# A change to a kernel

A Trainium2 kernel in Tile. Each change is traced through the code before it is run; then its result is given, and at the end why.

## The inputs

From the reference program:

~~~python
D_MODEL = 1024
BATCH = 1
SEQ = 512
DEPTH = 1
GRID_W = 64
CTX_LEN = 256
N_MOD = 6
EPS = 1e-6
NEG_INF = -1e30
D_MIX = D_MODEL
NA_HEAD_DIM = 64
D_NA = D_MIX // 2
NA_HEADS = D_NA // NA_HEAD_DIM
NA_WIN_H = 8
NA_WIN_W = 16
RPB_H = 2 * NA_WIN_H - 1
RPB_W = 2 * NA_WIN_W - 1
D_HY = D_MIX // 4
HY_ORDER = 2
HY_SHORT = 3
HY_EMB = 33
HY_FILT = 64
HY_FAST_DECAY = 0.3
HY_SLOW_DECAY = 1.5
HY_TARGET = 1e-2
D_CF = D_MIX - D_NA - D_HY
CF_KERNEL = 31
D_IN = 3 * D_NA + (HY_ORDER + 1) * D_HY + 2 * D_CF
N_EXPERTS = 16
EC_CAPACITY = 2
EXPERT_FF = 2 * D_MODEL
kernel_name = 'hybrid_na_hyena_conformer_ecmoe_dit'
~~~

The reference program's inputs, by name, type and shape:

~~~text
x: float32 [1, 512, 1024]
c: float32 [1, 1024]
ctx: float32 [1, 256, 1024]
c_ctx: float32 [1024]
w_mod: float32 [1, 1024, 6144]
b_mod: float32 [1, 6144]
norm1_g: float32 [1, 1024]
norm2_g: float32 [1, 1024]
w_in: float32 [1, 1024, 2816]
na_rpb: float32 [1, 8, 15, 31]
hy_short_w: float32 [1, 3, 768]
hy_short_b: float32 [1, 768]
hy_filt_w1: float32 [1, 33, 64]
hy_filt_b1: float32 [1, 64]
hy_filt_freq: float32 [1, 64]
hy_filt_w2: float32 [1, 64, 64]
hy_filt_b2: float32 [1, 64]
hy_filt_w3: float32 [1, 64, 1024]
hy_bias_d: float32 [1, 2, 256]
cf_dw_w: float32 [1, 31, 256]
cf_dw_b: float32 [1, 256]
cf_ln_g: float32 [1, 256]
cf_ln_b: float32 [1, 256]
w_out: float32 [1, 1024, 1024]
router_w: float32 [1, 1024, 16]
expert_w1: float32 [1, 16, 1024, 2048]
expert_w3: float32 [1, 16, 1024, 2048]
expert_w2: float32 [1, 16, 2048, 1024]
final_norm_g: float32 [1024]
~~~

## The kernel

This version passes the check below. Parts that the changes do not touch are left out, as marked.

~~~python
import math
from collections import deque
from contextlib import ExitStack
import concourse.bass as bass
import concourse.tile as tile
from concourse import mybir
from concourse._compat import with_exitstack
FT = mybir.dt.float32
FR = mybir.dt.float32r
I32 = mybir.dt.int32
U32 = mybir.dt.uint32
AF = mybir.ActivationFunctionType
OP = mybir.AluOpType
AX = mybir.AxisListType
PSUM = bass.MemoryType.PSUM
D = 1024
S = 512
NCTX = 256
E = 16
CAP = 64
FF = 2048
EPS = 1e-6
NU = 21
RPBW = 63
P1 = {}
_n = 0
for _name, _w in (("c", 8), ("cc", 8), ("n1", 8), ("n2", 8), ("sw", 18), ("sb", 6), ("cw", 62), ("cb", 2),
                  ("lg", 2), ("lb", 2), ("rw", 128), ("fw1", 64), ("fw2", 128), ("fb", 3)):
    P1[_name] = slice(_n, _n + _w)
    _n += _w
P1N = _n
C1 = {}
_n = 0
for _name, _w in (("id", 128), ("mask", 96)):
    C1[_name] = slice(_n, _n + _w)
    _n += _w
C1N = _n
KB = [0, 8, 24, 32]
TYPE = [0, 1, 1, 2]
OFF = [15, 7, -1]
@with_exitstack
def hybrid_kernel(ctx: ExitStack, tc: tile.TileContext, a, out: bass.AP):
    nc = tc.nc
    small = ctx.enter_context(tc.tile_pool(name="small", bufs=1))
    big = ctx.enter_context(tc.tile_pool(name="big", bufs=NU))
    work = ctx.enter_context(tc.tile_pool(name="work", bufs=9))
    psum = ctx.enter_context(tc.tile_pool(name="psum", bufs=2, space=PSUM))
    used = [0]
    ready = {}
    limit = [12]
    def U(name, dt=FT):
        used[0] += 1
        assert used[0] <= NU, name
        return big.tile([128, 2048], dt, name=name, tag="U")
    loads = deque()
    def pump(keep=0):
        while loads and loads[0] is not None and used[0] < NU - keep and len(ready) < limit[0]:
            loads.popleft()()
    def free(k=1, keep=0):
        used[0] -= k
        pump(keep)
    def free_only(k=1):
        used[0] -= k
    def psA(name="psA"):
        return psum.tile([128, 512], FT, name=name, tag="A", bufs=4)
    def psT(name="psT"):
        return psum.tile([128, 512], FT, name=name, tag="T", bufs=2)
    def psY(name="psY"):
        return psum.tile([128, 512], FT, name=name, tag="Y", bufs=2)
    def W(name="w", dt=FT):
        return work.tile([128, 514], dt, name=name, tag="w")[:, 0:512]
    mm = nc.tensor.matmul
    alt = [0]
    def copy(out_, in_):
        alt[0] ^= 1
        if alt[0]:
            nc.scalar.activation(out_, in_, AF.Copy)
        else:
            nc.vector.tensor_copy(out_, in_)
    p1 = small.tile([128, P1N], FT, name="p1")
    nc.scalar.dma_start(p1, a["p1"])
    c1 = small.tile([128, C1N], FT, name="c1")
    nc.scalar.dma_start(c1, a["c1"])
    ident = c1[:, C1["id"]]
    bmod = small.tile([32, 512], FT, name="bmod", tag="s2")
    nc.scalar.dma_start(bmod, a["bmod"])
    eps = small.tile([128, 1], FT, name="eps")
    nc.vector.memset(eps, EPS)
    ones = small.tile([128, 128], FT, name="ones")
    nc.vector.memset(ones, 1.0 / 256.0)
    g1bc = small.tile([128, D], FT, name="g1bc")
    A1 = small.tile([128, 2, 8], FT, name="A1")
    B1 = small.tile([128, 2, 8], FT, name="B1")
    A2 = small.tile([128, 8], FT, name="A2")
    B2 = small.tile([128, 8], FT, name="B2")
    rwA = small.tile([128, 8, 32], FT, name="rwA")
    nc.vector.memset(rwA, 0.0)
    rsum = small.tile([128, 16], FT, name="rsum")
# ... lines 99 to 102 left out
    rwB = small.tile([128, 16], FT, name="rwB")
    def small_t(name, n, dt=FT, bufs=4):
        return work.tile([128, n], dt, name=name, tag=name, bufs=bufs)
    def rsqrt_mean(dst, ss, n):
        v = small_t("rv", n)
        t = small_t("rt", n)
        y = small_t("ry", n, I32)
        nc.vector.tensor_scalar(v, ss, 1.0 / D, EPS, op0=OP.mult, op1=OP.add)
        nc.vector.tensor_scalar(y, v.bitcast(I32), -0.5, 1597463007.0, op0=OP.mult, op1=OP.add)
        nc.vector.tensor_scalar(v, v, -0.5, None, op0=OP.mult)
        yf = y.bitcast(FT)
        for i in range(3):
            if n == 1:
                nc.vector.scalar_tensor_tensor(t, yf, v, yf, op0=OP.mult, op1=OP.mult)
            else:
                nc.vector.tensor_mul(t, yf, yf)
                nc.vector.tensor_mul(t, t, v)
            nc.vector.scalar_tensor_tensor(dst if i == 2 else yf, t, 1.5, yf, op0=OP.add, op1=OP.mult)
    x = a["x"].rearrange("(b p) d -> p b d", p=128)
    def load(key, src, view=lambda t: t):
        def go():
            t = U("ld")
            nc.sync.dma_start(view(t), src)
            ready[key] = t
        loads.append(go)
    def take(key):
        while key not in ready:
            assert loads and used[0] < NU, key
            go = loads.popleft()
            if go is not None:
                go()
        return ready.pop(key)
    def load_x(tag, i):
        def go():
            t = U("ld")
            nc.sync.dma_start(t.rearrange("p (b d) -> p b d", b=2), x[:, 2 * i:2 * i + 2])
            ready[tag, i] = t
        loads.append(go)
    v512 = lambda t: t.rearrange("p (k n) -> p k n", n=512)
    def load_dz():
        t = U("ld")
        nc.sync.dma_start(t[0:33, 1024:1536], a["zt"])
        nc.sync.dma_start(t[0:1, 1536:2048], a["drow"])
        nc.sync.dma_start(t[:, :1024].rearrange("p (j n) -> p j n", n=256),
                          a["decay"].rearrange("(j p) n -> p j n", p=128))
        ready["dz"] = t
    loads.append(load_dz)
    load_x("x", 0)
    def load_w3():
        t = U("ld")
        nc.sync.dma_start(t[0:64, :1024], a["fw3"])
        nc.sync.dma_start(t[64:128, :1024], a["fw3"])
        ready["fw3"] = t
    loads.append(load_w3)
    load_x("x", 1)
    def load_wm(g, k):
        c0 = 512 * ADA_C0[g]
        if g < 2:
            load(("wm", g, k), a["w_mod"][k * 128:(k + 1) * 128, c0:c0 + 2048])
        else:
            load(("wm", g, k), a["w_mod"][k * 256:(k + 1) * 256, c0:c0 + 1024].rearrange("(k p) n -> p k n", p=128),
                 lambda t: t.rearrange("p (k n) -> p k n", n=1024))
    ADA_C0 = [0, 4, 8, 10]
    def load_win(c, u):
        n, c0 = CH[c]
        w_in = a["w_in"][:, c0:c0 + n]
        kk = 2048 // n
        load(("win", c, u), w_in[u * kk * 128:(u + 1) * kk * 128].rearrange("(k p) n -> p k n", p=128),
             lambda t: t.rearrange("p (k n) -> p k n", n=n))
    CH = {"cf": (512, 2304), "hy0": (512, 1536), "hy1": (256, 2048), "q": (512, 0), "k": (512, 512), "v": (512, 1024)}
    for k in range(8):
        load_wm(0, k)
        if k == 3:
            load("dft", a["dft"].rearrange("(j p) f -> p j f", p=128), v512)
    load_win("cf", 0)
    load_win("cf", 1)
    load_wm(1, 0)
    load_win("hy1", 0)
    for k in range(1, 8):
# ... lines 182 to 184 left out
        if k == 5:
            load("wf", a["wf"].rearrange("(j p) m f -> p j (m f)", p=128), lambda t: t.rearrange("p (j n) -> p j n", n=1024))
    load_win("hy0", 1)
    load("wi", a["wi"].rearrange("(j p) m t -> p j (m t)", p=128), v512)
    for k in range(4):
        load_wm(2, k)
    load("ctx", a["ctx"].rearrange("(j p) d -> p j d", p=128), lambda t: t.rearrange("p (k n) -> p k n", n=1024))
    for c in "qvk":
        if c != "q":
            loads.append(None)
        load_win(c, 0)
        load_win(c, 1)
    loads.append(None)
    for u in (1, 0):
        for n in range(2):
            load(("wo", n, u), a["w_out"][u * 512:(u + 1) * 512, n * 512:(n + 1) * 512].rearrange("(k p) n -> p k n", p=128),
                 v512)
            if u and not n:
                load_x("xr", 0)
                load_x("xr", 1)
    for e in range(E):
        for k in range(8):
            load(("w1", e, k), a["w1"][e, k * 128:(k + 1) * 128, :])
            load(("w3", e, k), a["w3"][e, k * 128:(k + 1) * 128, :])
        if e == 0:
            for k in range(4):
                load_wm(3, k)
        for j in range(8):
            load(("w2", e, j), a["w2"][e, j * 256:(j + 1) * 256].rearrange("(k p) n -> p k n", p=128),
                 lambda t: t.rearrange("p (k n) -> p k n", n=1024))
    def norm_rows(src, n, dst, ss, name):
        for i in range(n):
            nc.scalar.activation(dst[i], src[i], AF.Square, accum_out=ss[:, i:i + 1])
        rs = small.tile([128, n], FT, name=name)
        rsqrt_mean(rs, ss[:, :n], n)
        for i in range(n):
            nc.vector.tensor_scalar(dst[i], src[i], rs[:, i:i + 1], None, op0=OP.mult)
    xa = [take(("x", 0)), take(("x", 1))]
    ss = small.tile([128, 4], FT, name="ssx")
    xn = [U("xn0"), U("xn1")]
    pump(8)
    half = lambda t, i: t[:, i * D:(i + 1) * D]
    norm_rows([half(xa[b // 2], b % 2) for b in range(4)], 4, [half(xn[b // 2], b % 2) for b in range(4)], ss, "rsx")
    free_only(2)
    hr = [U("hr0"), U("hr1")]
    def transpose_rows(src, n, dst, ncol):
        for i in range(n):
            for k4 in range(2):
                p = psT("pT")
                for k in range(4):
                    nc.tensor.transpose(p[:, k * 128:(k + 1) * 128],
                                        src[i][:, (4 * k4 + k) * 128:(4 * k4 + k + 1) * 128], ident)
                copy(dst(k4, i), p.rearrange("p (k n) -> p k n", n=128) if n == 2 else
                     p.rearrange("p (k r c) -> p k r c", r=2, c=64))
    transpose_rows([half(xn[b // 2], b % 2) for b in range(4)], 4,
                   lambda k4, b: v512(hr[k4]).rearrange("p k (c r) -> p k r c", r=8)[:, :, 2 * b:2 * b + 2], 512)
    free_only(2)
    sc2 = small.tile([128, 2, 8], FT, name="sc2")
    nc.scalar.activation(sc2.rearrange("p v k -> p (v k)"), p1[:, 0:16], AF.Silu)
    SC = small.tile([128, 8, 32], FT, name="SC")
# ... lines 245 to 250 left out
    TWO_PI = 2 * math.pi
    C_HI = 6.28125
    C_MID = float(int((TWO_PI - C_HI) * 2 ** 21)) / 2 ** 21
    C_LO = TWO_PI - C_HI - C_MID
    MAGIC = 12582912.0
    def filt_layer(dst, w, rhs, b):
        m = dst.shape[0]
        ps = psA("pF")
# ... lines 259 to 302 left out
    K = []
# ... lines 304 to 317 left out
    def adaln(g):
        ncol, c0 = ADA[g]
        ps = psY("pM")
# ... lines 321 to 339 left out
        def bcast(dst, i, m):
            q = psY("pB")
            for j, r in enumerate(i):
                mm(q[m * j:m * j + m], ident[pr, r:r + 1].to_broadcast([32 * ncol, m]), row[pr], start=True, stop=True)
            copy(dst, q)
# ... lines 345 to 351 left out
        mT = work.tile([128, 4, 8], FT, name="mT", tag="mT", bufs=2)
# ... lines 353 to 355 left out
        def ab(dst, j, v, gain):
            d = dst.rearrange("p (j b) -> p j b", j=2)
            if gain is None:
                nc.vector.tensor_copy(d, m4[:, j:j + 2, v])
            else:
                nc.vector.scalar_tensor_tensor(d, m4[:, j:j + 2, v], 1.0, gain.rearrange("p (j b) -> p j b", j=2),
                                               op0=OP.add, op1=OP.mult)
# ... lines 363 to 370 left out
        else:
# ... lines 372 to 377 left out
            nc.vector.tensor_scalar(rwB, q[:, 0:16], -1.0, None, op0=OP.mult)
        yield
    ADA_KEEP = [6, 5, 5, 3]
    ADA = [(4, 0), (4, 4), (2, 8), (2, 10)]
    sm, df = filt_out()
    for _ in adaln(0):
        pass
    def modulate_split(src, n, v, name):
        nu = (8 * n) // 2048
        hi = [U(name + "h", FR) for _ in range(nu)]
        lo = [U(name + "l", FR) for _ in range(nu)]
        per = 2048 // n
        at = lambda t, k: t[k // per].rearrange("p (k n) -> p k n", n=n)[:, k % per]
        for k in range(8):
            nc.vector.tensor_scalar(src(k), src(k), A1[:, v, k:k + 1], B1[:, v, k:k + 1], op0=OP.mult, op1=OP.add)
            nc.scalar.activation(at(hi, k), src(k), AF.Copy)
            nc.vector.tensor_sub(at(lo, k), src(k), at(hi, k).bitcast(FT))
        return (lambda k: at(hi, k)), (lambda k: at(lo, k))
    hh, hl = modulate_split(lambda k: v512(hr[k // 4])[:, k % 4], 512, 0, "h")
    free_only(2)
    spectrum(sm, df)
    pump(6)
    def split(raw, keep):
        hi = U("wh", FR)
        lo = U("wl", FR)
        for i in range(4):
            s = slice(i * 512, (i + 1) * 512)
            nc.scalar.activation(hi[:, s], raw[:, s], AF.Copy)
            nc.gpsimd.tensor_sub(lo[:, s], raw[:, s], hi[:, s].bitcast(FT))
        free(1, keep)
        return hi, lo
    def mm3(ps, l, r, start, stop):
        mm(ps, l[0], r[0], start=start, stop=False)
        mm(ps, l[0], r[1], start=False, stop=False)
        mm(ps, l[1], r[0], start=False, stop=stop)
    mixh, mixl = {}, {}
    def mix_alloc(i):
        mixh[i] = U(f"mixh{i}", FR)
        mixl[i] = U(f"mixl{i}", FR)
    def mix_store(i, k, src):
        h = v512(mixh[i])[:, k]
        nc.scalar.activation(h, src, AF.Copy)
        nc.vector.tensor_sub(v512(mixl[i])[:, k], src, h.bitcast(FT))
    glu = U("glu")
    ycv = U("ycv")
    glt = [glu[:, i * 1024:i * 1024 + 542] for i in range(2)]
    yc = [v512(ycv)[:, i] for i in range(2)]
    tr = lambda t: t.rearrange("p (r c) -> p c r", r=8)
    cr = lambda t: t.rearrange("p (c r) -> p c r", r=8)
    for i in range(2):
        nc.vector.memset(glt[i][:, 0:15], 0.0)
        nc.vector.memset(glt[i][:, 527:542], 0.0)
    cw = p1[:, P1["cw"]].rearrange("p (i k) -> p i k", i=2)
    sig = {}
    def evac_cf(m, ps):
        if m >= 2:
            sig[m - 2] = W("sig")
            nc.scalar.activation(sig[m - 2], ps, AF.Sigmoid)
        else:
            nc.vector.tensor_mul(tr(glt[m][:, 15:527]), cr(ps), cr(sig[m]))
    def conv_cf():
        for i in range(2):
            nc.vector.tensor_scalar(yc[i], glt[i][:, 0:512], cw[:, i, 0:1],
                                    p1[:, P1["cb"].start + i:P1["cb"].start + i + 1], op0=OP.mult, op1=OP.add)
            for j in range(1, 31):
                nc.vector.scalar_tensor_tensor(yc[i], glt[i][:, j:j + 512], cw[:, i, j:j + 1], yc[i],
                                               op0=OP.mult, op1=OP.add)
                if j % 2 == 0:
                    yield
    def ln_cf():
        ps = psY("pL")
# ... lines 449 to 451 left out
        for i in range(2):
            nc.vector.tensor_sub(yc[i], yc[i], ps)
            sq.append(W("sq"))
            nc.scalar.activation(sq[i], yc[i], AF.Square)
        yield
        ps = psY("pL")
        for i in range(2):
# ... lines 459 to 461 left out
        nc.scalar.activation(sd, ps, AF.Sqrt, bias=eps)
# ... lines 463 to 473 left out
    def evac_hy(i, ps):
# ... lines 475 to 478 left out
        u = work.tile([128, 514], FT, name="u", tag="w")
# ... lines 480 to 487 left out
    def hyena():
# ... lines 489 to 492 left out
        for o in range(2):
# ... lines 494 to 511 left out
            Y = U("Y")
# ... lines 513 to 548 left out
    HALF = [slice(0, 64), slice(64, 128)]
    def evac_q(m, ps):
        if m % 2 == 0:
            Q.append(U("Q", FR))
        for s in range(2):
            r, o = HALF[s], HALF[1 - s]
            c = slice((2 * (m % 2) + s) * 512, (2 * (m % 2) + s + 1) * 512)
            nc.scalar.activation(Q[-1][r, c], ps[r], AF.Copy, scale=-0.125)
            nc.vector.scalar_tensor_tensor(Q[-1][o, c], ps[r], -0.125, Q[-1][r, c].bitcast(FT), op0=OP.mult, op1=OP.subtract)
    def dup_k(hi, lo, ps):
        for s in range(2):
            r, o = HALF[s], HALF[1 - s]
            nc.scalar.activation(hi[s][r], ps[r], AF.Copy)
            nc.scalar.activation(hi[s][o], ps[r], AF.Copy)
            nc.vector.tensor_sub(lo[r], ps[r], hi[s][r].bitcast(FT))
    def evac_k(m, ps):
        t = KK[m]
        dup_k([t[:, 0:512], t[:, 512:1024]], t[:, 1024:1536], ps)
    def evac_v(b, ps):
        if b == 0:
            kv["v"] = U("v")
        copy(v512(kv["v"])[:, b], ps)
    PKEEP = [11]
    PK = [2, 4, 2, 1]
    def project(c, ntile, evac, order=None, ctx_part=None, keep=0):
        n, _ = CH[c]
# ... lines 575 to 577 left out
        parts = []
# ... lines 579 to 603 left out
    def drive(main, *bg):
        bg = [b for b in bg if b is not None]
        for _ in main:
            for b in list(bg):
                if next(b, "end") == "end":
                    bg.remove(b)
        return bg
    def finish(*gens):
        for g in gens:
            for _ in g:
                pass
# ... lines 615 to 623 left out
    def ctx_prep():
# ... lines 625 to 628 left out
        ssc = small.tile([128, 2], FT, name="ssc")
# ... lines 630 to 642 left out
    finish(ctxp, hyg)
    def ctx_k(parts):
        ch, cl = kv["hc"]
        KK.extend([U("KK", FR) for _ in range(4)])
        kv["kcl"] = U("kcl", FR)[:, 0:1024].rearrange("p (m n) -> p m n", n=256)
        for m2 in range(2):
            ps = psA("pC").rearrange("p (m n) -> p m n", n=256)
            for mi in range(2):
# ... lines 651 to 656 left out
                dup_k([t[:, 1536:1792], t[:, 1792:2048]], kv["kcl"][:, m], ps[:, mi])
    def ctx_v(parts):
        ch, cl = kv["hc"]
        for j in range(2):
            ps = psA("pC")
            s = slice(j * 128, (j + 1) * 128)
            for kg in range(8):
                hi, lo = parts[kg // 4]
                mm3(ps, (ch(kg)[:, s], cl(kg)[:, s]), (hi[:, kg % 4], lo[:, kg % 4]), kg == 0, kg == 7)
                if kg == 3:
                    yield
            copy(vc[:, j], ps)
            yield
# ... lines 670 to 674 left out
    mask = c1[:, C1["mask"]].rearrange("p (t n) -> p t n", t=3)
    rp = a["rpb"]
    TM = {}
    def build_tm(hp):
        TM[hp] = U("tm").rearrange("p (n w) -> p n w", w=256)
        nc.gpsimd.memset(TM[hp][:, 6], 0.0)
        for s in range(2):
            g = W("g")[:, 0:8 * RPBW]
            src = bass.AP(tensor=rp.tensor, offset=rp.offset + (2 * hp + s) * 15 * RPBW,
                          ap=[[1, 16], [RPBW, 8], [1, 7 * RPBW + 48]])
            nc.gpsimd.dma_start(g[:, 0:7 * RPBW + 48], src)
            gv = g.rearrange("p (r w) -> p w r", w=RPBW)
            for t in range(3):
                nc.gpsimd.tensor_sub(TM[hp][:, 2 * t + s].rearrange("p (j r) -> p j r", r=8),
                                     mask[:, t, :, None].to_broadcast([128, 32, 8]),
                                     gv[:, 46 - OFF[t]:(14 - OFF[t] if OFF[t] < 15 else None):-1, ::-1])
    parts = []
    for u in range(2):
        parts.append([t.rearrange("p (k n) -> p k n", n=512) for t in split(take(("win", "k", u)), 5)])
    ctx_k(parts)
    free_only(2)
    build_tm(0)
    loads.popleft()
    pump()
    wov = {}
    def load_wo(n, u, keep):
        hi, lo = split(take(("wo", n, u)), keep)
        wov[n, u] = (v512(hi), v512(lo))
    pss = [psA("pP") for _ in range(4)]
    for u in range(2):
        for m in range(4):
            s = slice(m * 128, (m + 1) * 128)
            for k in range(4):
                hi, lo = parts[u]
                mm3(pss[m], (hi[:, k, s], lo[:, k, s]), (hh(4 * u + k), hl(4 * u + k)), u + k == 0, u + k == 4)
            if u:
                evac_k(m, pss[m])
        if u == 0:
            free_only(2)
            load_wo(0, 1, 2)
    free(6, 4)
    vodd = U("vodd")
    vv = v512(kv["v"])
    vo = v512(vodd)
    for i in range(3):
        nc.gpsimd.dma_start(vo[0:64, i], vv[64:128, i])
        nc.gpsimd.dma_start(vo[64:128, i], vv[0:64, i + 1])
    mix_alloc(0)
    def out_part(n):
        for b in range(4):
            ps = psA("pX")
            for k in range(4):
                mm3(ps, [v512(m[1])[:, k, 128 * b:128 * b + 128] for m in (mixh, mixl)],
                    [w[:, k] for w in wov[n, 1]], k == 0, k == 3)
                yield
            s = slice(n * 512, (n + 1) * 512)
            t = W("t")
            nc.vector.tensor_mul(t, ps, g1bc[:, s])
            nc.gpsimd.tensor_add(xblk(b)[:, s], xblk(b)[:, s], t)
    xblk = lambda b: xr[b // 2][:, (b % 2) * D:(b % 2 + 1) * D]
    tok = small.tile([128, 4], FT, name="tok")
    nc.gpsimd.iota(tok, pattern=[[128, 4]], base=0, channel_multiplier=1, allow_small_or_imprecise_dtypes=True)
    aff2 = small.tile([16, 256], FT, name="aff2")
    ssq = small.tile([128, 4, 2], FT, name="ssq")
    affT = small.tile([16, 512], FT, name="affT")
    rsT = small.tile([128, 4], FT, name="rsT")
    def scores(hp, b, s):
        r = HALF[s]
        qt, kk = Q[hp // 2], KK[hp]
        q0 = (2 * (hp % 2) + s) * 512 + 128 * b
        q = qt[:, q0:q0 + 128]
        k0 = 8 * KB[b]
        ps = psA("pS")
        mm(ps[:, 0:256], q, kk[:, s * 512 + k0:s * 512 + k0 + 256], start=True, stop=False)
        mm(ps[:, 0:256], q[r], kk[r, 1024 + k0:1024 + k0 + 256], start=False, stop=True)
        mm(ps[:, 256:512], q, kk[:, 1536 + 256 * s:1792 + 256 * s], start=True, stop=False)
        mm(ps[:, 256:512], q[r], kv["kcl"][r, hp], start=False, stop=True)
        p = W("P")
        i = 2 * TYPE[b] + s
        m2 = small_t("m2", 4, bufs=6)
        nc.vector.tensor_tensor_reduce(out=p.rearrange("p (a n) -> p a n", a=2), in0=ps.rearrange("p (a n) -> p a n", a=2),
                                       in1=TM[hp][:, i:7:6 - i], scale=1.0, scalar=3e38,
                                       op0=OP.add, op1=OP.min, accum_out=m2[:, 0:1])
        nc.scalar.activation(p, p, AF.Exp, scale=-1.0, bias=m2[:, 0:1], accum_out=m2[:, 1:2])
        nc.vector.reciprocal(m2[:, 2:3], m2[:, 1:2])
        nc.vector.tensor_scalar(p, p, m2[:, 2:3], None, op0=OP.mult)
        return p
    def ptrans(p):
        t = psT("pT")
        for i in range(4):
            nc.tensor.transpose(t[:, i * 128:(i + 1) * 128], p[:, i * 128:(i + 1) * 128], ident)
        pt = W("PT")
        copy(pt, t)
        return pt
    def av(b, hp, pts):
        ps = psY("pO")
        for i in range(4):
            for s in range(2):
                h = 2 * hp + s
                v = vblk(KB[b] + 16 * i) if i < 2 else vc[:, i - 2]
                mm(ps[64 * s:64 * s + 64, 0:128], v[:, 64 * h:64 * h + 64], pts[s][:, i * 128:(i + 1) * 128],
                   start=(i == 0), stop=(i == 3))
        h = tr(v512(mixh[0])[:, hp])[:, 16 * b:16 * b + 16]
        nc.scalar.activation(h, cr(ps[:, 0:128]), AF.Copy)
        nc.vector.tensor_sub(tr(v512(mixl[0])[:, hp])[:, 16 * b:16 * b + 16], cr(ps[:, 0:128]), h.bitcast(FT))
    def attention():
        ps = deque()
        pend = deque()
        steps = [(hp, b, s) for hp in range(4) for b in range(4) for s in range(2)]
        parts = [out_part(0), out_part(1)]
        build_tm(1)
        for i in range(len(steps) + 2):
            if i < len(steps):
                ps.append(scores(*steps[i]))
            if i < 16:
                next(parts[0])
            elif i < 32:
                next(parts[1])
            if i >= 2:
                hp, b, s = steps[i - 2]
                pend.append(ptrans(ps.popleft()))
                if s == 1:
                    av(b, hp, [pend.popleft(), pend.popleft()])
                    if b == 3:
                        free(2 + hp % 2, PK[hp])
                        if hp < 2:
                            build_tm(hp + 2)
                        if hp in (1, 2):
                            load_wo(hp - 1, 0, 2)
            if i == 15:
                finish(parts[0])
                free_only(2)
                load_wo(1, 1, 2)
        finish(parts[1])
        free(4, 2)
    def out_proj(n, b):
        ps = psA("pX")
        for k in range(4):
            mm3(ps, [v512(m[0])[:, k, 128 * b:128 * b + 128] for m in (mixh, mixl)],
                [w[:, k] for w in wov[n, 0]], k == 0, k == 3)
            yield
        s = slice(n * 512, (n + 1) * 512)
        t = W("t")
        nc.vector.tensor_mul(t, ps, g1bc[:, s])
        nc.vector.tensor_add(xblk(b)[:, s], xblk(b)[:, s], t)
        nc.scalar.activation(t, xblk(b)[:, s], AF.Square, accum_out=ssq[:, b, n:n + 1])
    xTr = {}
    def x_rows(b, k4):
        p = psT("pT")
        for k in range(4):
            nc.tensor.transpose(p[:, k * 128:(k + 1) * 128], xblk(b)[:, (4 * k4 + k) * 128:(4 * k4 + k + 1) * 128], ident)
        xTr[b, k4] = W("xT")
        copy(xTr[b, k4], p)
    def route(b):
        s1 = small_t("s1", 1)
        nc.vector.tensor_add(s1, ssq[:, b, 0:1], ssq[:, b, 1:2])
        rs = rsT[:, b:b + 1]
        rsqrt_mean(rs, s1, 1)
        x_rows(b, 1)
        yield
        pl = psY("pR")
        for k4 in range(2):
            for k in range(4):
                mm(pl[32 * k:32 * k + 32, 0:128], rwA[:, 4 * k4 + k], xTr[b, k4][:, k * 128:(k + 1) * 128],
                   start=(k4 == 0), stop=(k4 == 1))
        lt = W("lt")[:, 0:128]
        nc.scalar.activation(lt, pl[:, 0:128], AF.Copy)
        yield
        p2 = psY("pR")
        mm(p2[:, 0:16], lt, rsum, start=True, stop=True)
        lg = small_t("lg", 16)
        nc.vector.scalar_tensor_tensor(lg, p2[:, 0:16], rs, rwB, op0=OP.mult, op1=OP.add)
        mx = small_t("mx", 1)
        nc.vector.tensor_reduce(out=mx, in_=lg, axis=AX.X, op=OP.min)
        ex = small_t("ex", 16)
        sm_ = small_t("sme", 2)
        nc.scalar.activation(ex, lg, AF.Exp, scale=-1.0, bias=mx, accum_out=sm_[:, 0:1])
        nc.vector.reciprocal(sm_[:, 1:2], sm_[:, 0:1])
        nc.vector.tensor_scalar(ex, ex, sm_[:, 1:2], None, op0=OP.mult)
        yield
        p3 = psY("pR")
        nc.tensor.transpose(p3[0:16, 0:128], ex, ident)
        nc.vector.tensor_copy(affT[:, 128 * b:128 * b + 128], p3[0:16, 0:128])
    def modulate2(dst, src, k):
        alt[0] ^= 1
        if alt[0]:
            nc.scalar.activation(dst, src, AF.Identity, scale=A2[:, k:k + 1], bias=B2[:, k:k + 1])
        else:
            nc.vector.tensor_scalar(dst, src, A2[:, k:k + 1], B2[:, k:k + 1], op0=OP.mult, op1=OP.add)
    vals = small.tile([16, 2, CAP], FT, name="vals")
    idxf = small.tile([16, 2, CAP], FT, name="idxf")
    lv = [small.tile([16, CAP], FT, name=f"lv{i}") for i in range(2)]
    li = [small.tile([16, CAP], U32, name=f"li{i}") for i in range(2)]
    lf = [small.tile([16, CAP], FT, name=f"lf{i}") for i in range(2)]
    def best(i, t0, t1):
        src, nxt = affT[:, t0:t1], aff2[0:16, 0:t1 - t0]
        todo = None
        for r in range(CAP // 8):
            s = slice(8 * r, 8 * r + 8)
            nc.vector.max(lv[i][:, s], src)
            if todo is not None:
                nc.vector.max_index(*todo)
            todo = (li[i][:, s], lv[i][:, s], src)
            if r < CAP // 8 - 1:
                nc.vector.match_replace(out=nxt, in_to_replace=lv[i][:, s], in_values=src, imm_value=-1.0)
            src, nxt = nxt, src
        nc.vector.max_index(*todo)
        nc.vector.tensor_scalar(lf[i], li[i], float(t0), None, op0=OP.add)
    xr = [take(("xr", 0)), take(("xr", 1))]
    attention()
    free(4, 1)
    limit[0] = 99
    pump(1)
    def steps(g, at):
        for i, _ in enumerate(g):
            for other in at.get(i, ()):
                next(other, None)
    def one(f, *args):
        f(*args)
        yield
    PE = {mybir.EngineType.PE}
    first = [out_proj(n, b) for b in range(2) for n in range(2)]
    for g in first:
        for _ in range(3):
            next(g)
    rt = [route(b) for b in range(4)]
    left = lambda b: one(x_rows, b, 0)
    with tc.manual_schedule(engines={mybir.EngineType.PE}):
        finish(*first)
        steps(out_proj(0, 2), {1: [left(0)], 2: [rt[0]], 3: [left(1)]})
        steps(out_proj(1, 2), {0: [rt[1]], 1: [rt[0]], 2: [rt[1]], 3: [rt[0]]})
        steps(out_proj(0, 3), {0: [rt[1]], 1: [rt[0]], 2: [rt[1], left(2)]})
        steps(out_proj(1, 3), {0: [left(3)], 1: [rt[2]], 2: [rt[2]]})
        next(rt[3])
        finish(rt[2], rt[3])
    free(6, 1)
    best(0, 0, 256)
    best(1, 256, 512)
    sel = small.tile([16, CAP], FT, name="sel")
    bc = lambda t: t[:, None, :].to_broadcast([16, 2, CAP])
    rv = lambda t: t[:, ::-1]
    nc.vector.tensor_tensor(sel, lv[0], rv(lv[1]), op=OP.is_ge)
    nc.vector.tensor_sub(lf[0], lf[0], rv(lf[1]))
    nc.vector.tensor_mul(sel, sel, lf[0])
    nc.vector.tensor_tensor(idxf, bc(sel), rv(lf[1])[:, None, :].to_broadcast([16, 2, CAP]), op=OP.add)
    nc.vector.tensor_tensor(vals, bc(lv[0]), rv(lv[1])[:, None, :].to_broadcast([16, 2, CAP]), op=OP.max)
    pi = psY("pI")
    nc.tensor.transpose(pi[:, 0:16], idxf.rearrange("e a b -> e (a b)"), ident[0:16, 0:16])
    nc.tensor.transpose(pi[:, 16:32], vals.rearrange("e a b -> e (a b)"), ident[0:16, 0:16])
    ig = small.tile([128, 32], FT, name="ig")
    nc.vector.tensor_copy(ig, pi[:, 0:32])
    def gather(i):
        pb = psY("pB")
        for s in range(2):
            mm(pb[:, 64 * s:64 * s + 64], ident[0:16, 2 * i + s:2 * i + s + 1].to_broadcast([16, 128]), idxf[:, 0],
               start=True, stop=True)
        g = W("ohg")
        for b in range(4):
            nc.vector.tensor_scalar(g[:, 128 * b:128 * b + 128], pb[:, 0:128], tok[:, b:b + 1], rsT[:, b:b + 1],
                                    op0=OP.is_equal, op1=OP.mult)
        yield
        for k4 in range(2):
            p = psT("pT")
            for k in range(4):
                for b in range(4):
                    mm(p[:, k * 128:(k + 1) * 128], xblk(b)[:, (4 * k4 + k) * 128:(4 * k4 + k + 1) * 128],
                       g[:, b * 128:(b + 1) * 128], start=(b == 0), stop=(b == 3))
                modulate2(xT[:, 4 * k4 + k], p[:, k * 128:(k + 1) * 128], 4 * k4 + k)
                yield
    def scatter(e, yg, oh):
        for c in range(4):
            for h in range(2):
                pr = slice(64 * h, 64 * h + 64)
                ps = psT("pZ")
                mm(ps, oh[pr, 128 * c:128 * c + 128], yg[pr], start=True, stop=True)
                s = slice(512 * h, 512 * h + 512)
                nc.vector.tensor_add(ablk(c)[:, s], (ablk if e else xblk)(c)[:, s], ps)
    iota, g2h = g1bc[:, 0:512], g1bc[:, 512:1024]
    nc.gpsimd.iota(iota, pattern=[[1, 512]], base=0, channel_multiplier=0, allow_small_or_imprecise_dtypes=True)
    xhU = U("xh")
    xT = half(xhU, 0).rearrange("p (k n) -> p k n", k=8)
    hT = half(xhU, 1).rearrange("p (f n) -> p f n", f=16)
    first = gather(0)
    next(first)
    nc.gpsimd.dma_start(p1[0:8, 0:128], a["fng"].rearrange("(r p) -> r p", p=128))
    prev = None
    acc = []
    ablk = lambda b: half(acc[b // 2], b % 2)
    def base(c, h):
        mm(z[c][h], ident, ablk(c)[:, 512 * h:512 * h + 512], start=True, stop=False)
    for e in range(E):
        if e == E - 1:
            ctx.enter_context(tc.manual_schedule(engines={mybir.EngineType.PE}))
        cs = slice(64 * (e % 2), 64 * (e % 2) + 64)
        last = e == E - 1
        oh = W("oh", FR if last else FT)
        nc.vector.tensor_scalar(oh, iota, ig[:, e:e + 1], None, op0=OP.is_equal)
        pa = [psA("pa") for _ in range(4)]
        for k in range(8):
            if e == 0:
                next(first)
            w1, w3 = take(("w1", e, k)), take(("w3", e, k))
            for f in range(4):
                s = slice(512 * f, 512 * f + 512)
                mm(pa[f][0:64], xT[:, k, cs], w1[:, s], start=(k == 0), stop=(k == 7))
                mm(pa[f][64:128], xT[:, k, cs], w3[:, s], start=(k == 0), stop=(k == 7))
            free(2, 2 if e == 1 and k < 2 else 0)
            if k == 1 and prev is not None:
                if e == 1:
                    acc = [U("acc0"), U("acc1")]
                scatter(*prev)
            if last and k == 6:
                for h in range(2):
                    p = psT("pB")
                    for r in range(4):
                        mm(p[:, 128 * r:128 * r + 128], ident[0:8, 4 * h + r:4 * h + r + 1].to_broadcast([8, 128]),
                           p1[0:8, 0:128], start=True, stop=True)
                    copy(fg[:, 512 * h:512 * h + 512], p)
            if last and k == 4:
                fg = half(U("fg"), 0)
        au = [W("au") for _ in range(4)]
        for f in range(4):
            copy(au[f], pa[f])
        if e % 2 == 1 and e + 1 < E:
            finish(gather(e // 2 + 1))
            if e + 3 == E:
                free_only(2)
        if last:
            z = [[psA("z"), psA("z")] for c in range(2)]
        for f in range(4):
# ... lines 1005 to 1010 left out
            sl = work.tile([128, 4, 64], FT, name="sl", tag="sl", bufs=2)
            nc.scalar.activation(sl, pv[:, :, 0], AF.Silu)
            nc.vector.tensor_mul(hT[:, 4 * f:4 * f + 4], sl, pv[:, :, 1])
        if last:
            z += [[psT("z"), psT("z")]]
        py = psY("py")
        for j in range(8):
            w2 = take(("w2", e, j))
            for i in range(2):
                f = 2 * j + i
                for h in range(2):
                    mm(py[64 * h:64 * h + 64], hT[:, f], w2[:, i * 1024 + 512 * h:i * 1024 + 512 * h + 512],
                       start=(f == 0), stop=(f == 15))
            free(1, 0)
            if last and j in (2, 5):
                base(2, j // 3)
        if e == 0:
            for _ in adaln(3):
# ... lines 1029 to 1035 left out
    for h in range(2):
        r, o, cs = HALF[h], HALF[1 - h], slice(512 * h, 512 * h + 512)
        copy(ys[r, cs], yg[r])
        nc.vector.tensor_sub(ys[o, cs], yg[r], ys[r, cs].bitcast(FT))
    z.append([psY("z"), psY("z")])
    for h in range(2):
        base(3, h)
    for c in range(4):
        o = half(U("o"), 0)
        s2 = small_t("s2", 2)
        for h in range(2):
            mm(z[c][h], oh[:, 128 * c:128 * c + 128], ys[:, 512 * h:512 * h + 512], start=False, stop=True)
            nc.scalar.activation(o[:, 512 * h:512 * h + 512], z[c][h], AF.Square, accum_out=s2[:, h:h + 1])
        s1 = small_t("s1", 1)
        nc.vector.tensor_add(s1, s2[:, 0:1], s2[:, 1:2])
        sd, v, r0, t, rs = (small_t(i, 1) for i in ("rv", "rt", "mx", "rv", "r1"))
        nc.scalar.activation(sd, s1, AF.Sqrt, scale=1.0 / D, bias=eps)
        nc.vector.tensor_scalar(v, s1, -0.5 / D, -0.5 * EPS, op0=OP.mult, op1=OP.add)
        nc.vector.reciprocal(r0, sd)
        nc.vector.scalar_tensor_tensor(t, r0, v, r0, op0=OP.mult, op1=OP.mult)
        nc.vector.scalar_tensor_tensor(rs, t, 1.5, r0, op0=OP.add, op1=OP.mult)
        for h in range(2):
            s = slice(512 * h, 512 * h + 512)
            nc.vector.scalar_tensor_tensor(o[:, s], z[c][h], rs, fg[:, s], op0=OP.mult, op1=OP.mult)
            nc.sync.dma_start(out[128 * c:128 * c + 128, s], o[:, s])
def _constants():
    import numpy as np
    f32 = np.float32
    f = np.concatenate([np.arange(256), 511 - np.arange(256)])
    th = lambda t2: np.pi * (((2 * f[:, None] + 1) * t2[None, :]) % 4096) / 2048.0
    sg = np.where(f % 2 == 0, 1.0, -1.0)[:, None]
    j2 = 2 * np.arange(512)
    tp = np.concatenate([np.arange(0, 512, 2), np.arange(1, 512, 2)])
    dft = np.concatenate([np.cos(th(j2)).T[tp, :256], (sg * np.sin(th(j2))).T[tp, :256]], axis=1)
    h2 = 2 * np.arange(256) + 1
    wp = np.cos(th(h2)) + sg * np.sin(th(h2))
    wm = np.cos(th(h2)) - sg * np.sin(th(h2))
    wf = np.stack([wp.T, wm.T], axis=1)
    wi = np.stack([wp, wm], axis=1) / 1024.0
    pos = np.arange(512, dtype=f32)[:, None]
    t = pos / f32(511)
    fb = np.linspace(1e-4, 15, 16, dtype=f32)[None, :]
    ang = (fb * f32(2.0 * math.pi) * pos / f32(512)).astype(f32)
    z = np.concatenate([t, np.cos(ang), -np.sin(ang)], axis=-1).astype(f32)
    rate = np.abs(np.linspace(math.log(1e-2) / 1.5, math.log(1e-2) / 0.3, 256, dtype=f32))
    decay = np.exp((-t * rate).astype(f32))
    c1 = np.zeros((128, C1N), f32)
    c1[:, C1["id"]] = np.eye(128)
    mask = np.zeros((128, 3, 32))
    for ty, b in enumerate((0, 1, 3)):
        for p in range(128):
            col = 16 * b + p // 8
            lo = min(max(col - 8, 0), 48)
            key = KB[b] + np.arange(32)
            mask[p, ty] = np.where((key >= lo) & (key < lo + 16), 0.0, 1e30)
    c1[:, C1["mask"]] = mask.reshape(128, -1)
    return {k: np.ascontiguousarray(v.astype(f32)) for k, v in
            dict(dft=dft, wf=wf, wi=wi, zt=z[tp].T, decay=decay[tp], c1=c1).items()}
def _layout(i):
    import numpy as np
    f32 = np.float32
    p1 = np.zeros((128, P1N), f32)
    cols = lambda v: v.reshape(-1, 128).T
    p1[:, P1["c"]] = cols(i["c"][0])
    p1[:, P1["cc"]] = cols(i["c_ctx"])
    p1[:, P1["n1"]] = cols(i["norm1_g"][0])
    p1[:, P1["n2"]] = cols(i["norm2_g"][0])
    p1[:, P1["sw"]] = i["hy_short_w"][0].reshape(3, 6, 128).transpose(2, 1, 0).reshape(128, 18)
    p1[:, P1["sb"]] = cols(i["hy_short_b"][0])
    p1[:, P1["cw"]] = i["cf_dw_w"][0].reshape(31, 2, 128).transpose(2, 1, 0).reshape(128, 62)
    p1[:, P1["cb"]] = cols(i["cf_dw_b"][0])
    p1[:, P1["lg"]] = cols(i["cf_ln_g"][0])
    p1[:, P1["lb"]] = cols(i["cf_ln_b"][0])
    p1[:, P1["rw"]] = i["router_w"][0].reshape(8, 128, 16).transpose(1, 0, 2).reshape(128, 128)
    p1[:33, P1["fw1"]] = i["hy_filt_w1"][0]
    p1[:64, P1["fw2"]] = np.concatenate([i["hy_filt_w2"][0]] * 2, axis=1)
    p1[:, P1["fb"]] = np.concatenate(
        [np.stack([i["hy_filt_b1"][0], i["hy_filt_freq"][0], i["hy_filt_b2"][0]], axis=1)] * 2, axis=0)
    bmod = np.zeros((32, 512), f32)
    bmod[:12] = i["b_mod"][0].reshape(12, 512)
    rpb = np.zeros((8, 15, RPBW), f32)
    rpb[:, :, 16:47] = i["na_rpb"][0]
    rpb = rpb[:, ::-1, ::-1]
    return dict(x=i["x"][0], ctx=i["ctx"][0], p1=p1, bmod=bmod, drow=i["hy_bias_d"][0].reshape(1, 512),
                fw3=i["hy_filt_w3"][0], rpb=rpb, w_mod=i["w_mod"][0], w_in=i["w_in"][0], w_out=i["w_out"][0],
                w1=i["expert_w1"][0], w3=i["expert_w3"][0], w2=i["expert_w2"][0], fng=i["final_norm_g"])
_OUTS = [((512, 1024), 'float32')]
def kernel(**inputs):
# ... lines 1124 to 1132 left out
    for name, v in host.items():
        v = _np.ascontiguousarray(v)
        arrays[f"in_{name}_dram"] = v
        args[name] = nc.dram_tensor(f"in_{name}_dram", v.shape, _mybir.dt.from_np(v.dtype), kind="ExternalInput").ap()
    shape, dtype = _OUTS[0]
    o = nc.dram_tensor("out_0_dram", shape, _mybir.dt.from_np(_np.dtype(dtype)), kind="ExternalOutput").ap()
    with _tile.TileContext(nc, schedule_with_timeline_sim=True) as tc:
        hybrid_kernel(tc, args, o)
    r = _run(nc, [arrays], core_ids=[0])
    return r.results[0]["out_0_dram"].reshape(1, 512, 1024)
~~~

## The check

Each version is built for the chip and then run in the instruction-level simulator with its race detector on. The run must end, and the outputs must be finite and agree with the reference within bounds. A version can fail by a data race, a semaphore race, a deadlock, NaN or inf, wrong values, a read of memory that it has not written, or a refusal by the build. The simulator fills memory that was never written with NaN and refuses most reads of bytes that still belong to an earlier tile. Tile gives a tile its slot at its first write; tiles of one tag take their slots in the order in which the code first writes them, while other ready work may be reordered; a deadlock over slots is found when the kernel is built. The race detector takes semaphore waits and drains, with what follows from them, as order. Queue order serves between TensorE's matmuls and transposes, except in the row-tile case below; on another engine it does not order a compute instruction's write after an earlier compute instruction's read, whatever the distance. It also counts as data races, when nothing orders them, two engines on one PSUM bank and 32-partition quadrant, reads included; two matmuls from different row tiles of one tiling mode into one bank and quadrant; and two Pool instructions in which different Q7 cores both read or both write the same 16 partitions, the cores being counted from each operand's start partition. A wait on an engine's compute instruction covers its earlier compute instructions. Most reads of SBUF or PSUM bytes last written under another tensor's name are refused, padding included.

## Change 1, to the kernel above

~~~diff
--- before.py
+++ after.py
@@ -805,8 +805,10 @@
                 finish(parts[0])
                 free_only(2)
                 load_wo(1, 1, 2)
-        finish(parts[1])
-        free(4, 2)
+            if i == 31:
+                finish(parts[1])
+                free(4, 2)
+            yield
     def out_proj(n, b):
         ps = psA("pX")
         for k in range(4):
@@ -881,10 +883,10 @@
         nc.vector.max_index(*todo)
         nc.vector.tensor_scalar(lf[i], li[i], float(t0), None, op0=OP.add)
     xr = [take(("xr", 0)), take(("xr", 1))]
-    attention()
-    free(4, 1)
     limit[0] = 99
-    pump(1)
+    att = attention()
+    for _ in range(30):
+        next(att)
     def steps(g, at):
         for i, _ in enumerate(g):
             for other in at.get(i, ()):
@@ -893,19 +895,29 @@
         f(*args)
         yield
     PE = {mybir.EngineType.PE}
-    first = [out_proj(n, b) for b in range(2) for n in range(2)]
-    for g in first:
-        for _ in range(3):
-            next(g)
     rt = [route(b) for b in range(4)]
     left = lambda b: one(x_rows, b, 0)
+    go = lambda *g: [next(i, None) for i in g]
+    finish(out_proj(0, 0))
+    go(att)
+    finish(out_proj(1, 0))
+    go(att, left(0), rt[0])
+    finish(out_proj(0, 1))
+    go(att, rt[0])
+    finish(out_proj(1, 1))
+    go(att, rt[0], left(1), rt[1])
+    free(4, 1)
+    last = [out_proj(n, b) for b in (2, 3) for n in (0, 1)]
+    for g in last:
+        go(g, g, g)
     with tc.manual_schedule(engines={mybir.EngineType.PE}):
-        finish(*first)
-        steps(out_proj(0, 2), {1: [left(0)], 2: [rt[0]], 3: [left(1)]})
-        steps(out_proj(1, 2), {0: [rt[1]], 1: [rt[0]], 2: [rt[1]], 3: [rt[0]]})
-        steps(out_proj(0, 3), {0: [rt[1]], 1: [rt[0]], 2: [rt[1], left(2)]})
-        steps(out_proj(1, 3), {0: [left(3)], 1: [rt[2]], 2: [rt[2]]})
-        next(rt[3])
+        go(rt[1])
+        finish(last[0], last[1])
+        go(rt[1])
+        finish(last[2])
+        go(left(2), rt[2])
+        finish(last[3])
+        go(rt[2], left(3), rt[3])
         finish(rt[2], rt[3])
     free(6, 1)
     best(0, 0, 256)
~~~

### Trace

1. The diff in order.
   - `attention()`: `finish(parts[1])` and `free(4, 2)` move from after the loop to `i == 31`, and every trip ends in `yield`. Touched: the U count, psA "pX", W "t".
   - `limit[0] = 99` now precedes attention, and `free(4, 1)`/`pump(1)` there go. `att` is advanced 30 times.
   - The early `first` generators are replaced. `out_proj` for b = 0 and 1 is finished between attention trips, and `left(0)`, `rt[0]`, `left(1)`, `rt[1]` are advanced there. `free(4, 1)` follows.
   - `last` opens four `out_proj` for b = 2 and 3. A new manual PE section advances `rt[1]`, `rt[2]`, `rt[3]`. Touched: tags A, T, Y, w, and `affT`, `rsT`, `ssq`.

2. Trips of `att`. `steps` has 32 entries and the loop has 34 trips, 0 to 33. Thirty `next` calls run trips 0 to 29, and four `go(att...)` run 30, 31, 32, 33. The last trip stops at its `yield` with its body complete. All trips are traced.

3. Does `out_proj(n, b)` read `mixh[0]` and `mixl[0]` columns that `av` has written? It reads columns 128*b for all hp. The last writer for b is `av(b, 3)`, at step 24+2b+1, trip 27+2b: 27, 29, 31, 33. `out_proj` with b=0 follows trip 29. With b=1 it follows trips 31 and 32, and with b=2, 3 it follows trip 33. Every read lies after its write in the trace, so Tile draws the dependency.

4. Weights: `load_wo(hp - 1, 0, 2)` runs at the ends of hp 1 and 2, trips 17 and 25, so `wov[0,0]` and `wov[1,0]` exist by trip 29.

5. Is `xblk(b)` summed completely before the Square? `out_part(1)` is advanced once per trip from 16. Its tail for b=0 runs in trip 20, b=1 in 24, b=2 in 28, and b=3 in `finish(parts[1])` at 31. `out_proj(1, b)` comes later each time. `out_part(0)` ended at 15. The `ssq` values are complete sums.

6. U count. Before attention, the frees account for mix1 2, Q 2, v, kcl, vc, KK 4, TM 1, wo01 2: 14, taking `vc` as the fourth tile of `free(4, 1)` (its allocation is left out). `free(6, 4)` pumps to 17, then vodd and mix0 make 20, and `build_tm(1)` 21.
   - Trip 9: 19, then `build_tm(2)` 20. Trip 15: 18, split 20, free 19.
   - Trip 17: 16, pump 17, tm 18, split 20, free 19.
   - Trip 25: 17, pump 19, split 21, free 20.
   - Trip 31: `free(4, 2)` gives 16, pump 19. Trip 33: `free(3, 1)` gives 16, pump 20.
   - `free(4, 1)`: 16, pump 20. `free(6, 1)`: 14, pump 20, then `xh` 21.
   The assert `used[0] <= NU` holds. `len(ready)` reaches only 4 at trip 31, so the earlier 99 admits no extra load during the earlier trips.

7. Are U tiles freed early? At trip 31 the four are `wov[1,1]` and mix1, last read by `next(parts[1])` earlier in that trip. TM, KK and Q are last read by `scores` in trip 31. vodd is last read in trip 31, v and vc in trip 33, before `free(4, 1)`. None is read after its count is given back.

8. W slots, 9 of them. After trip 29: P28, P29. After 31: P30, P31. With `left(0)` and `rt[0]` two xT join: 4. Trip 32 adds PT30 and drops P30, after which `rt[0]` swaps two xT for `lt`. After trip 33: lt, then two xT for b=1. Transients "t" add one. The count stays below 9.

9. PSUM. Tag A: `out_part(1)` holds one bank from trip 28 to 31, and the scores and one `out_proj` use the other three. `last` opens exactly four pX. Inside the manual part nothing else takes A, and `finish(last[0], last[1])` closes two by fourth matmul groups whose operands are ready. Tags T and Y are evacuated within each segment. No hold crosses into a circular wait.

10. Now the segments of `route(b)`. There are three `yield`s: after `x_rows(b, 1)`, after the `lt` copy, and after `nc.vector.tensor_scalar(ex, ex, sm_[:, 1:2], ...)`. The fourth segment holds `nc.tensor.transpose(p3[0:16, 0:128], ex, ident)` and `nc.vector.tensor_copy(affT[:, 128 * b:128 * b + 128], p3[0:16, 0:128])`. Four advances are therefore needed.

11. Advances of `rt[0]`: `go(att, left(0), rt[0])`, `go(att, rt[0])`, `go(att, rt[0], left(1), rt[1])`: three. It appears nowhere else, because the manual section names only `rt[1]`, `rt[2]`, `rt[3]`. It stops at its third `yield`, so `affT[:, 0:128]` gets no copy.

12. Advances of `rt[1]`: one in the same last `go(att, ...)`, then two `go(rt[1])`: three. `affT[:, 128:256]` gets no copy either. `finish(rt[2], rt[3])` completes only b = 2 and 3.

13. Does the old schedule give four? For `rt[0]`: index 2 of `out_proj(0,2)`, indices 1 and 3 of `out_proj(1,2)`, index 1 of `out_proj(0,3)`: four. For `rt[1]`: 0 and 2, then 0 and 2: four. The need for four is confirmed, and the new one is short by one each.

14. Could other code write these columns? `affT` is `small.tile([16, 512], ...)`, and its only printed writers besides `route` are in `best`. There, `src, nxt = affT[:, t0:t1], aff2[...]` with a swap makes affT a `match_replace` output only at r=1, after r=0 has read it. The first instruction of `best(0, 0, 256)` is `nc.vector.max(lv[0][:, 0:8], affT[:, 0:256])`. All 256 columns are unwritten then. The tile does have a slot, through the writes to 256:512, so the address is valid and the content is the NaN fill. No schedule supplies the missing copy.

15. Remaining places. `rsT` and `ssq` are written in earlier segments for all b. `left(2)` and `left(3)` precede the second segments of `rt[2]` and `rt[3]`, so `xTr` keys exist. `go` on a finished generator returns None. No Python error arises.

16. Forecast. Slots, counts and order hold. The certain fault is that `rt[0]` and `rt[1]` stop before the transposes that fill `affT[:, 0:256]`, and `best(0, 0, 256)` reads those bytes. The NaN that would follow in the routing is a consequence, so the read of never-written memory should be met first.

Verdict before the run: it reads memory that it has not written, or goes out of bounds (chance of passing: 3 in 100).

### Result

The version read memory that it had not written, or went out of bounds.

~~~text
RuntimeError: Attempt to read data for sbuf tensor affT_1880 (id: 200) accessed memory that's uninitialized
~~~

## Trying a fix

Steps 10 to 12 found this fault. The message names `affT`, whose columns 0:128 and 128:256 lack the fourth segments of `rt[0]` and `rt[1]`. A repair has to advance each once more before `best(0, 0, 256)`; the manual section has room between the `last` groups.

~~~diff
--- before.py
+++ after.py
@@ -914,7 +914,7 @@
         go(rt[1])
         finish(last[0], last[1])
-        go(rt[1])
+        go(rt[0], rt[1])
         finish(last[2])
-        go(left(2), rt[2])
+        go(rt[1], left(2), rt[2])
         finish(last[3])
         go(rt[2], left(3), rt[3])
~~~

Both generators now get four advances, so all 512 columns of `affT` are written before `best`. Each added segment takes one "Y" bank and evacuates it at once, and `ex` has four buffers, so no slot cycle should arise in the fixed TensorE order. No U or W tile is added. The remaining risk is a fault elsewhere in the interleaving of attention and `out_proj`, such as a slot deadlock, which the early stop hid. Chance of passing: 86 in 100.

The patched version read memory that it had not written, or went out of bounds.

~~~text
RuntimeError: Attempt to read data for sbuf tensor mixh0_1874 (id: 195) accessed memory that's potentially conflicting with
  - wl_1577 (line 54, id: 179)
~~~

### A second try, on top of the first

The first try's cause was right; its fault is not the one reported now. The message says bytes of `mixh0` were read while last written as `wl`. `av` stores through `tr`, which splits 512 columns as `(r c)` with r=8: for one `b` it writes columns 64*r + 16*b to +15 for every r. `out_proj(n, b)` reads the run 128*b to 128*b+127, thus parts of all four `b`. Step 3 took them as the same columns. `finish(out_proj(0, 0))` follows trip 29, but slice k=3 is complete only after `av(3, 3)` in trip 33. Slices k=0 to 2 are complete at trip 25. A repair can hold k=3 of every projection until trip 33; opening four with three steps each between the trips keeps the overlap.

~~~diff
--- before.py
+++ after.py
@@ -899,13 +899,10 @@
     left = lambda b: one(x_rows, b, 0)
     go = lambda *g: [next(i, None) for i in g]
-    finish(out_proj(0, 0))
-    go(att)
-    finish(out_proj(1, 0))
-    go(att, left(0), rt[0])
-    finish(out_proj(0, 1))
-    go(att, rt[0])
-    finish(out_proj(1, 1))
-    go(att, rt[0], left(1), rt[1])
+    first = [out_proj(n, b) for b in range(2) for n in range(2)]
+    for g in first:
+        go(g, g, g, att)
     free(4, 1)
+    finish(*first)
+    go(left(0), rt[0], rt[0], rt[0], left(1), rt[1])
     last = [out_proj(n, b) for b in (2, 3) for n in (0, 1)]
     for g in last:
~~~

Before trip 33 only slices k=0 to 2 are read, all stored by trip 25; k=3 follows it. The new holds are the risk: at trip 31 `out_part(1)` and two projections keep three of the four "A" banks and leave one for the scores. The third opens after `finish(parts[1])`, the fourth after the last scores. Both `rt[0]` and `rt[1]` still get four advances. A slot cycle or another hidden fault remains possible. Chance of passing: 85 in 100.

The patched version passed the check.

The passing run confirms that the two patches together suffice; the first alone ran and failed on `mixh0`, the second alone was not run, and the patched version was not run on a chip. The patch cures both faults. It keeps slices k=0 to 2 of four projections between the trips. It gives up completing b=0 and b=1 there, and the early starts of `left(0)` and `rt[0]`, which now follow trip 33, as those of `left(1)` and `rt[1]` already did.

## Why change 1 failed

The code decides the first case: a generator runs only as far as it is advanced, and the check refuses unwritten memory. Before the change each `route(b)` ran to its end before `best`.

A chip would be harmed: the third segments compute the affinities of tokens 0 to 255 in `ex`, but no instruction moves them into `affT`, so `best(0, 0, 256)` would choose tokens from leftover bytes.

The second fault has its own rule: Tile orders a read after the writes that stand before it in the program, and a producer placed later cannot supply it. Before the change `attention()` finished before any `out_proj` started.

That fault was already in the failing version, whose run stopped elsewhere. No run shows why the message for `affT` came first.

The trace in hindsight. Steps 10 to 12 decided the first message, with step 14 excluding another writer; three advances each is correct.

Step 3 is false: "The last writer for b is `av(b, 3)`" and "Every read lies after its write in the trace". All four `av` calls of hp = 3 (trips 27, 29, 31, 33) write into every 128-column block, so `out_proj` for b = 0 and b = 1 read before the last writers. The second run stopped on this, and the patched version moves those reads. Step 16's "order hold" falls with it.

Step 14's "only at r=1" is false: `affT` is the `match_replace` output at r = 1, 3 and 5. Its conclusion stands, since `max` reads at r = 0.

Step 6 guessed `vc` from left-out lines.

To carry over. When generators are advanced by hand in a new order, count the advances of each against its `yield`s plus one. When a consumer moves before the last producers, expand strided views such as `tr` into column numbers before matching blocks.
